# A change to a kernel

A Trainium2 kernel in Tile. Each change is traced through the code before it is run; then its result is given, and at the end why.

## The reference

~~~python
import jax, jax.numpy as jnp
from jax import lax
import numpy as np
D_MODEL = 1024
BATCH = 1
SEQ = 1024
DEPTH = 1
CHUNK = 64
Q_BLOCK = 128
SB_HEADS = 8
SB_HEAD_DIM = 64
SB_WIDTH = SB_HEADS * SB_HEAD_DIM
HG_HEADS = 4
HG_HEAD_DIM = 128
HG_WIDTH = HG_HEADS * HG_HEAD_DIM
N_BRANCH = 2
D_FF = 4 * D_MODEL
IN_COLS = 3 * SB_WIDTH + 4 * HG_WIDTH + N_BRANCH * D_MODEL
EPS = 1e-6
kernel_name = "hybrid_stickbreak_hgrn2_gated_merge"
def rmsnorm(x, g):
    xf = x.astype(jnp.float32)
    y = xf * lax.rsqrt(jnp.mean(xf * xf, axis=-1, keepdims=True) + EPS)
    return y * g.astype(jnp.float32)
def split_heads(t, n_heads):
    b, s, w = t.shape
    return t.reshape(b, s, n_heads, w // n_heads).transpose(0, 2, 1, 3)
def merge_heads(t):
    b, h, s, d = t.shape
    return t.transpose(0, 2, 1, 3).reshape(b, s, h * d)
def stick_breaking_attention(q, k, v):
    b, h, s, dh = q.shape
    nb = s // Q_BLOCK
    scale = dh ** -0.5
    qb = q.reshape(b, h, nb, Q_BLOCK, dh).transpose(2, 0, 1, 3, 4)
    kpos = jnp.arange(s)
    def block(args):
        qi, i = args
        qpos = i * Q_BLOCK + jnp.arange(Q_BLOCK)
        z = jnp.einsum('bhqd,bhkd->bhqk', qi, k) * scale
        mask = kpos[None, :] < qpos[:, None]
        log_beta = jax.nn.log_sigmoid(z)
        log_rem = jnp.where(mask, log_beta - z, 0.0)
        between = lax.cumsum(log_rem, axis=3, reverse=True) - log_rem
        w = jnp.where(mask, jnp.exp(log_beta + between), 0.0)
        return jnp.einsum('bhqk,bhkd->bhqd', w, v)
    out = lax.map(block, (qb, jnp.arange(nb)))
    return out.transpose(1, 2, 0, 3, 4).reshape(b, h, s, dh)
def hgrn2_chunkwise(q, k, v, log_f):
    b, h, s, dk = q.shape
    dv = v.shape[-1]
    nc = s // CHUNK
    def to_chunks(t):
        return t.reshape(b, h, nc, CHUNK, t.shape[-1]).transpose(2, 0, 1, 3, 4)
    qc, kc, vc, gc = to_chunks(q), to_chunks(k), to_chunks(v), to_chunks(log_f)
    causal = jnp.arange(CHUNK)[:, None] >= jnp.arange(CHUNK)[None, :]
    def step(state, inp):
        qi, ki, vi, gi = inp
        bcum = jnp.cumsum(gi, axis=2)
        diff = bcum[:, :, :, None, :] - bcum[:, :, None, :, :]
        decay = jnp.exp(jnp.where(causal[:, :, None], diff, -jnp.inf))
        scores = jnp.einsum('bhtd,bhsd,bhtsd->bhts', qi, ki, decay)
        o = jnp.einsum('bhts,bhse->bhte', scores, vi) \
            + jnp.einsum('bhtd,bhde->bhte', qi * jnp.exp(bcum), state)
        b_last = bcum[:, :, -1:, :]
        k_dec = ki * jnp.exp(b_last - bcum)
        state = jnp.exp(b_last[:, :, 0, :])[..., None] * state \
            + jnp.einsum('bhsd,bhse->bhde', k_dec, vi)
        return state, o
    s0 = jnp.zeros((b, h, dk, dv), jnp.float32)
    _, o = lax.scan(step, s0, (qc, kc, vc, gc))
    return o.transpose(1, 2, 0, 3, 4).reshape(b, h, s, dv)
def hybrid_layer(x, layer, norm1_g, w_in, b_gate, lb_logits, hg_norm_g, w_o_sb, w_o_hg, w_out,
                 norm2_g, w_ff1, w_ff2):
    f32 = jnp.float32
    xn = rmsnorm(x, norm1_g[layer])
    u = xn @ w_in[layer].astype(f32)
    c = np.cumsum([SB_WIDTH, SB_WIDTH, SB_WIDTH, HG_WIDTH, HG_WIDTH, HG_WIDTH, HG_WIDTH, D_MODEL])
    q_sb, k_sb, v_sb, f_raw, i_hg, q_hg, g_hg, gate_sb, gate_hg = jnp.split(u, list(c), axis=-1)
    o_sb = stick_breaking_attention(split_heads(q_sb, SB_HEADS), split_heads(k_sb, SB_HEADS),
                                    split_heads(v_sb, SB_HEADS))
    o_sb = merge_heads(o_sb)
    lb_all = jnp.cumsum(jax.nn.softmax(lb_logits.astype(f32), axis=0), axis=0)
    lb = lb_all[layer]
    sig = jax.nn.sigmoid(f_raw)
    f = lb + (1.0 - lb) * sig
    log_f = jnp.log(f)
    k_hg = (1.0 - lb) * jax.nn.sigmoid(-f_raw)
    o_hg = hgrn2_chunkwise(split_heads(jax.nn.silu(q_hg), HG_HEADS), split_heads(k_hg, HG_HEADS),
                           split_heads(i_hg, HG_HEADS), split_heads(log_f, HG_HEADS))
    o_hg = rmsnorm(o_hg, hg_norm_g[layer].reshape(HG_HEADS, 1, HG_HEAD_DIM))
    o_hg = merge_heads(o_hg) * jax.nn.silu(g_hg)
    bg = b_gate[layer].astype(f32)
    g_a = jax.nn.sigmoid(gate_sb + bg[:D_MODEL])
    g_b = jax.nn.sigmoid(gate_hg + bg[D_MODEL:])
    merged = g_a * (o_sb @ w_o_sb[layer].astype(f32)) + g_b * (o_hg @ w_o_hg[layer].astype(f32))
    h = x.astype(f32) + merged @ w_out[layer].astype(f32)
    hn = rmsnorm(h, norm2_g[layer])
    a = jnp.square(jax.nn.relu(hn @ w_ff1[layer].astype(f32)))
    h = h + a @ w_ff2[layer].astype(f32)
    return h
def setup_inputs(seed: int = 0) -> dict:
    key = jax.random.key(seed)
    ks = jax.random.split(key, 14)
    f32 = jnp.float32
    def nrm(k, shape, fan_in):
        return jax.random.normal(k, shape, f32) * (fan_in ** -0.5)
    return {
        "x": jax.random.normal(ks[0], (BATCH, SEQ, D_MODEL), f32),
        "norm1_g": 1.0 + 0.05 * jax.random.normal(ks[1], (DEPTH, D_MODEL), f32),
        "w_in": nrm(ks[2], (DEPTH, D_MODEL, IN_COLS), D_MODEL),
        "b_gate": 0.05 * jax.random.normal(ks[3], (DEPTH, N_BRANCH * D_MODEL), f32),
        "lb_logits": 0.5 * jax.random.normal(ks[4], (DEPTH + 1, HG_WIDTH), f32),
        "hg_norm_g": 1.0 + 0.05 * jax.random.normal(ks[5], (DEPTH, HG_WIDTH), f32),
        "w_o_sb": nrm(ks[6], (DEPTH, SB_WIDTH, D_MODEL), SB_WIDTH),
        "w_o_hg": nrm(ks[7], (DEPTH, HG_WIDTH, D_MODEL), HG_WIDTH),
        "w_out": nrm(ks[8], (DEPTH, D_MODEL, D_MODEL), D_MODEL),
        "norm2_g": 1.0 + 0.05 * jax.random.normal(ks[9], (DEPTH, D_MODEL), f32),
        "w_ff1": nrm(ks[10], (DEPTH, D_MODEL, D_FF), D_MODEL),
        "w_ff2": nrm(ks[11], (DEPTH, D_FF, D_MODEL), D_FF),
        "final_g": 1.0 + 0.05 * jax.random.normal(ks[12], (D_MODEL,), f32),
    }
def reference(x, norm1_g, w_in, b_gate, lb_logits, hg_norm_g, w_o_sb, w_o_hg, w_out,
              norm2_g, w_ff1, w_ff2, final_g):
    h = x.astype(jnp.float32)
    for layer in range(DEPTH):
        h = hybrid_layer(h, layer, norm1_g, w_in, b_gate, lb_logits, hg_norm_g, w_o_sb, w_o_hg,
                         w_out, norm2_g, w_ff1, w_ff2)
    return rmsnorm(h, final_g).astype(x.dtype)
_drawn_inputs = setup_inputs
def setup_inputs(seed=0):
    import zlib
    import numpy as np
    out = dict(_drawn_inputs(seed))
    spreads = {}
    factors = {'b_gate': 6.422, 'lb_logits': 2.921, 'hg_norm_g': 3.533}
    for name, (base, spread) in spreads.items():
        noise = np.random.default_rng([zlib.crc32(name.encode()), seed]).standard_normal(out[name].shape)
        drawn = base * np.exp(spread * noise) if base else spread * noise
        out[name] = __import__('jax').numpy.asarray(drawn.astype(out[name].dtype))
    for name, factor in factors.items():
        out[name] = (out[name] * factor).astype(out[name].dtype)
    return out
~~~

## The kernel

This version passes the check below. Parts that the changes do not touch are left out, as marked.

~~~python
from collections import deque
from contextlib import ExitStack
import concourse.bass as bass
import concourse.tile as tile
from concourse import mybir
from concourse._compat import with_exitstack
from concourse.masks import make_identity
F32 = mybir.dt.float32
F32R = mybir.dt.float32r
I32 = mybir.dt.int32
U8 = mybir.dt.uint8
AF = mybir.ActivationFunctionType
# ... lines 13 to 17 left out
T = 1024
D = 1024
NT = T // P
# ... lines 21 to 30 left out
C_F, C_I, C_QH, C_GH = 1536, 2048, 2560, 3072
C_GA, C_GB = 3584, 4608
# ... lines 33 to 50 left out
):
# ... lines 52 to 54 left out
    W_IN, W_OSB, W_OHG, W_OUT = w_in[0], w_o_sb[0], w_o_hg[0], w_out[0]
# ... lines 56 to 79 left out
    def after(ins, earlier):
        if earlier is not None and earlier.ins is not ins.ins:
            tc.add_manual_dep(ins.ins, earlier.ins.name, NOSYNC, reason="issue order")
        return ins
    def open_block(name):
# ... lines 85 to 87 left out
        if name == "main":
            lane.ends.append(lane.last)
# ... lines 90 to 92 left out
    def pe(ins):
        lane = lanes[cur[0]]
        for g in lane.gates:
            after(ins, g)
        lane.last = ins
        return ins
# ... lines 99 to 103 left out
    def load(dst, src):
        last_load[0] = after(nc.sync.dma_start(dst, src), last_load[0])
    last_lo, attended, silu = [None], [None], [None]
    turns = {"on": False, "act": None, "dve": None}
    def in_turn(engine, ins):
        if turns["on"]:
            after(ins, turns[engine])
            turns[engine] = ins
        return ins
    hi_behind = [None]
    def hi_copy(dst, src):
        after(in_turn("act", nc.scalar.copy(dst, src)), hi_behind[0])
    def lo_sub(dst, src, hi):
        return in_turn(
# ... lines 118 to 120 left out
    def hi_lo(h, l, src):
        hi_copy(h, src)
        return lo_sub(l, src, h)
# ... lines 124 to 131 left out
        for _ in range(n):
            matmul(warm[:, 0:P], ident, ident, start=True, stop=True)
    keep_warm(10)
    expo = cpool.tile([P, NT], F32, tag="expo", name="expo")
    nc.gpsimd.memset(expo, -0.5)
    xt = []
    def load_x(tb):
        xt.append(slot(f"x{tb}"))
# ... lines 140 to 157 left out
    def turn_vectors(i, j):
        c0, n = (sum(n for _, n in v) for v in (vectors[:i], vectors[i:j]))
# ... lines 160 to 162 left out
        in_turn("dve", nc.vector.tensor_copy(prm[:, c0 : c0 + n], pt[:, :n]))
# ... lines 164 to 198 left out
    last_evac = [None]
    def token_rstd(src, name, scr):
        ssq = small.tile([P, 1], F32, tag="ssq1", name=f"{name}_ss", bufs=4)
        in_turn(
            "act", after(nc.scalar.activation(scr, src, AF.Square, accum_out=ssq), last_evac[0])
# ... lines 204 to 223 left out
    def norm_transpose(acts, half, b0, n, between=None):
# ... lines 225 to 238 left out
        for kt in range(KT):
# ... lines 240 to 246 left out
            in_turn("act", nc.scalar.activation(hi[:, cs], pb, AF.Identity, scale=g))
            in_turn(
# ... lines 249 to 258 left out
    class Quads:
# ... lines 260 to 264 left out
        def fill(self, q, b0, src, name):
            for kp in range(KT // 2):
# ... lines 267 to 277 left out
                last_evac[0] = after(
                    nc.scalar.copy(
                        self.part(self.raw[q, kp], b0, 2), pb.rearrange("p (k t) -> p k t", k=2)
                    ),
                    last_evac[0],
                )
                if q == 0:
                    self.split(1 + kp // 2, kp % 2, self.raw[q, kp], b0, 2)
        def split(self, i, kp, src, pr=0, n=4):
            if (i, kp) not in self.hl:
                self.hl[i, kp] = tuple(slot(f"sq{n_}{i}{kp}", F32R) for n_ in "hl")
            h, l = (self.part(t, pr, n) for t in self.hl[i, kp])
            self.last_lo = hi_lo(h, l, self.part(src, pr, n))
        def sums(self, pr, n, first=True, then=True):
            r = self.raw
            def tt(out, a, b, op):
                after(
# ... lines 295 to 302 left out
            for kp in range(2):
                if pr == 0 and first:
                    self.s1.append(slot(f"sq1{kp}"))
                if first:
# ... lines 307 to 312 left out
        def sum_form(self, i):
# ... lines 314 to 321 left out
            for kp in range(2):
                self.split(i, kp, src[kp])
        def form(self, i, k, c0=0, n=512):
            h, l = self.hl[i, k // 2]
            c = (k % 2) * 512 + c0
            return h[:, c : c + n], l[:, c : c + n]
    class Unit:
        late = False
# ... lines 330 to 338 left out
        def load(self, upto=None):
            self.raw = self.raw or []
            for i, dmas in list(enumerate(self.pieces))[len(self.raw) : upto]:
# ... lines 342 to 344 left out
                    r = wpool.tile([P, 1024], F32, tag="raw", name=f"{self.name}r{i}")
# ... lines 346 to 349 left out
                self.raw.append(r)
        def split(self, upto=None):
            self.load(upto)
            self.hl = self.hl or []
            for i, r in list(enumerate(self.raw))[len(self.hl) : upto]:
                if self.wide:
                    h = slot(f"{self.name}h{i}", F32R)
                    l = slot(f"{self.name}l{i}", F32R)
                else:
                    h = wpool.tile([P, 1024], F32R, tag="whi", name=f"{self.name}h{i}")
                    l = wpool.tile([P, 1024], F32R, tag="wlo", name=f"{self.name}l{i}")
                lo = after(after(hi_lo(h, l, r), last_lo[0]), attended[0])
                if self.name == "wf1":
                    after(lo, silu[0])
                self.hl.append((h, l))
    def cols_unit(name, parts):
        dmas, c = [], 0
        for mat, c0, n in parts:
            dmas.append((c, n, mat[:, c0 : c0 + n].rearrange("(k p) c -> p k c", p=P)))
            c += n
        return Unit(name, [dmas])
    class Stream:
# ... lines 372 to 376 left out
        def add(self, units, body):
            self.jobs.append((units, body))
            return len(self.jobs)
        def _start(self):
            units, body = self.jobs[self.pos]
            for u in units:
                u.split()
            if (self.pos > 0 or self.eager) and not units[-1].late:
                self.prefetch()
            self.gen = body()
        def prefetch(self):
            nxt = []
            for us, _ in self.jobs[self.pos + 1 :]:
                nxt += [u for u in us if u.hl is None]
                if len(nxt) >= 2:
                    break
            if nxt:
                nxt[0].split()
                nxt[0].split_t()
            if len(nxt) > 1:
                nxt[1].load()
# ... lines 398 to 415 left out
    st = Stream()
    def three(ps, wh, wl, xh, xl, first, last, goes_on=False):
        matmul(ps, wh, xh, start=first, stop=False, skip_group_check=goes_on)
        matmul(ps, wh, xl, start=False, stop=False, skip_group_check=goes_on)
        matmul(ps, wl, xh, start=False, stop=last, skip_group_check=goes_on)
    def proj_half(ps, hl, mov, nk, half, wcol=lambda k: k * P, ts=slice(0, 512)):
        wh, wl = hl
        for kt in range(nk):
# ... lines 424 to 426 left out
            if kt % 2 == 1:
                yield
    def proj_jobs(group, acts):
        def body():
            for half in range(2):
                for name, unit, ep in group:
                    ps = bank(f"{name}_{half}")
                    yield from proj_half(ps, unit.hl[0], acts.mov, KT, half)
                    ep(ps, half)
        return st.add([u for _, u, _ in group], body)
    def token_steps(name, unit, acts, tbs, epilogue, lo_last=False):
        for tb in tbs:
            ps = bank(f"{name}_{tb}")[:, 0:256]
            for lo in (False, True) if lo_last else (None,):
                for kt in range(KT):
                    sh, sl = acts.stat(kt, tb)
                    wh, wl = unit.hl[kt // 4]
                    cs = slice((kt % 4) * 256, (kt % 4 + 1) * 256)
                    if lo is None:
                        three(ps, sh, sl, wh[:, cs], wl[:, cs], kt == 0, kt == KT - 1)
                        if kt == 3:
                            yield
                    elif lo:
                        matmul(ps, sh, wl[:, cs], start=False, stop=kt == KT - 1)
                    else:
                        matmul(ps, sh, wh[:, cs], start=kt == 0, stop=False)
                        matmul(ps, sl, wh[:, cs], start=False, stop=False)
                if lo is False:
                    yield
            epilogue(ps, tb)
            yield
    def wide_unit(name, mat, c0):
        return Unit(
            name,
            [
                [
                    (
                        0,
                        256,
                        mat[k * 512 : (k + 1) * 512, c0 : c0 + 256].rearrange(
# ... lines 467 to 474 left out
    xn = Acts("xn")
    def norm1(tbs):
        for tb in tbs:
            t = xt[tb]
            r = token_rstd(t, f"n1_{tb}", slot(f"n1scr{tb}"))
            in_turn(
# ... lines 481 to 484 left out
    def v_epilogue(quad):
        def ep(ps, tb):
# ... lines 487 to 490 left out
            hi_lo(V[:, tb % 2, :, 0, :], V[:, tb % 2, :, 1, :], src)
        return ep
# ... lines 493 to 495 left out
    def qk_epilogue(h):
        def ep(ps, half):
# ... lines 498 to 507 left out
        return ep
    def v_unit(quad):
        return wide_unit(f"wv{quad}", W_IN, C_V + quad * 256)
    def v_job(quad):
        unit = v_unit(quad)
        return st.add(
            [unit], lambda: token_steps(f"pjv{quad}", unit, xn, range(NT), v_epilogue(quad))
# ... lines 515 to 518 left out
    def first_job():
        name, u_qk, ep = qk_item(0)
        u_v = v_unit(0)
        def body():
            v_ep = v_epilogue(0)
            for half, parts in enumerate((((0, 2), (2, 2)), ((0, 4),))):
                ps = bank(f"{name}_{half}")
                for b0, n in parts:
                    ts = slice(b0 * P, (b0 + n) * P)
                    yield from proj_half(ps[:, ts], u_qk.hl[0], xn.mov, KT, half, ts=ts)
                    if b0 + n == 4:
                        ep(ps, half)
                    if half == 0 and b0 > 0:
                        st.prefetch()
                    tb = 4 * half + b0
                    yield from token_steps("pjv0", u_v, xn, range(tb, tb + n), v_ep, tb == 0)
        return st.add([u_qk], body), u_qk, u_v
    j_first, u_qk0, u_v0 = first_job()
    j_qk = {0: j_first}
    for h in range(1, NHS):
        j_qk[h] = proj_jobs([qk_item(h)], xn)
# ... lines 540 to 544 left out
    lastsel, turn_lo = [None], [None]
    def scores(h, qb):
# ... lines 547 to 551 left out
        for s0 in range(0, nk, step):
# ... lines 553 to 555 left out
            for i, Q in enumerate((QH, QL)):
# ... lines 557 to 563 left out
            c0, e = int(s0 == 0), m - (s0 + m == nk)
            nc.scalar.activation(
                rm[:, s0 + c0 - 1 : s0 + m - 1], z[:, c0:m], AF.Sigmoid, scale=-0.125
            )
            nc.scalar.activation(bt[:, s0 : s0 + e], z[:, :e], AF.Sigmoid, scale=0.125)
# ... lines 569 to 573 left out
    def weights(h, qb):
        nk = (qb + 1) * P
        bt, rm = zs[h, qb]
        cut = qb == NT - 1
        parts = ((512, nk - 1), (0, 512)) if cut else ((0, nk - 1),)
        for i, (a, b) in enumerate(parts):
# ... lines 580 to 588 left out
            if i == 1 or (qb == 5 and h in (2,)):
                after(sc, turn_lo[0])
            m = mul(bt[:, a:b], bt[:, a:b], rm[:, a:b])
            if qb == 5:
                after(m, turn_lo[0])
    def turn(h, qb, between):
# ... lines 595 to 610 left out
        if par == 0:
            for t in tiles[-1]:
                after(nc.gpsimd.memset(t[:, (nkb - 1) % 4, qs].bitcast(F32), 0.0), lastsel[0])
        order = list(enumerate(tiles))
        for i, (th, tl) in order[::-1] if qb == NT - 1 else order:
# ... lines 616 to 618 left out
            if qb == NT - 1 and i == 0:
# ... lines 620 to 625 left out
            turn_lo[0] = hi_lo(
# ... lines 627 to 630 left out
    def values(h, qc):
# ... lines 632 to 649 left out
        nc.scalar.copy(tmp[r : r + DHS, :], po[other : other + DHS, :])
# ... lines 651 to 662 left out
    def f_epilogue(h):
        def ep(ps, half):
            pp, k = hg_slot(h, "pp", half), hg_slot(h, "k", half)
            nc.scalar.activation(k, ps, AF.Sigmoid, scale=-1.0)
# ... lines 667 to 671 left out
                out=pp,
                in0=pp,
                scalar1=oml[:, h : h + 1],
                scalar2=lb[:, h : h + 1],
                op0=ALU.mult,
                op1=ALU.add,
            )
        return ep
    def i_job(h):
        unit = wide_unit(f"wi{h}", W_IN, C_I + h * P)
        def ep(ps, tb):
            for j in range(2):
# ... lines 684 to 690 stand in the diff
            nc.scalar.activation(t, ps, AF.Sigmoid)
            silu[0] = mul(t, ps, t)
        return ep
    j_hg = {}
    def hg_jobs(h):
        for key, c0, ep in (
            ("f", C_F, f_epilogue(h)),
            ("q", C_QH, silu_epilogue(h, "q")),
            ("g", C_GH, silu_epilogue(h, "g")),
        ):
            if key == "g" and h % 2 == 0:
                i_job(h)
            u = cols_unit(f"w{key}{h}", [(W_IN, c0 + h * P, P)])
            j_hg[h] = proj_jobs([(f"pj{key}{h}", u, ep)], xn)
# ... lines 705 to 708 left out
    def make_masks():
# ... lines 710 to 716 left out
        def add_mask(l, m_if):
# ... lines 718 to 724 left out
            masks.append(m)
# ... lines 726 to 735 left out
    def hg_levels(h):
        dec, k, q = (hg[h, n] for n in ("pp", "k", "q"))
        sc = hg[h, "sc"] = slot(f"sc{h}")
        def scores_of(name):
            open_block("main")
            banks = []
            for half in range(2):
                S = bank(f"{name}_{half}")
                for c in range(4):
                    cs = slice((4 * half + c) * P, (4 * half + c + 1) * P)
                    matmul(S[:, c * P : (c + 1) * P], k[:, cs], q[:, cs], start=True, stop=True)
                banks.append(S)
            return banks
        def pairs_of(name, n, *products):
# ... lines 750 to 756 stand in the diff
            open_block("main")
            banks = []
            for c0 in range(0, n, 512):
                S = bank(f"{name}_{c0}")
                matmul(S, ones, h_[:, c0 : c0 + 512], start=True, stop=False)
                matmul(S, ones, l_[:, c0 : c0 + 512], start=False, stop=True)
                banks.append(S)
            return banks
        def blocks_of(t, H):
            return t.rearrange("p (n two h) -> p n two h", two=2, h=H)
        def lay(mask, S, H):
            right = sc.rearrange("p (c n two h) -> p c n two h", c=NT, two=2, h=H)[:, :, :, 1]
            m = blocks_of(mask, H)[:, :, 1].unsqueeze(1).to_broadcast([P, NT, P // (2 * H), H])
            nc.vector.copy_predicated(
                right, m, S.rearrange("p (c n h) -> p c n h", c=NT, h=H)
            )
        pairs = pairs_of(f"sd{h}", T, (k, q, 0))
        for _, cs in halves():
            mul(q[:, cs], q[:, cs], dec[:, cs])
        yield
        for l in range(7):
            H = 1 << l
# ... lines 779 to 795 left out
            else:
                open_block("main")
                S = bank(f"sl{h}_{l}")
                for i, s0 in enumerate(c * P + b for c in range(NT) for b in blocks):
# ... lines 800 to 806 left out
            for half_, cs in halves():
                kv, qv, dv = (blocks_of(t[:, cs], H) for t in (k, q, dec))
                left, right = (dv[:, :, i, H - 1 : H] for i in range(2))
                mul(kv[:, :, 0, :], kv[:, :, 0, :], right.to_broadcast([P, n, H]))
                mul(qv[:, :, 1, :], qv[:, :, 1, :], left.to_broadcast([P, n, H]))
                hg_level[0] = mul(right, right, left)
# ... lines 813 to 817 left out
            elif l == 2:
                for m, S in zip(masks[-2:], sums):
# ... lines 820 to 827 left out
            else:
                for i, b in enumerate(blocks):
                    src = S[0:H].rearrange("p (c b t) -> p c b t", c=NT, t=H)[:, :, i, :]
                    nc.scalar.copy(chunks(sc)[b : b + H, :, b + H : b + 2 * H], src)
            yield
    def hg_tail(h):
        dec, k, q, g, v, sc = (hg.pop((h, n)) for n in ("pp", "k", "q", "g", "v", "sc"))
        fc = small.tile([P, NT], F32, tag="fc", name=f"fc{h}")
# ... lines 836 to 838 left out
        for half in range(2):
# ... lines 840 to 844 left out
            nc.scalar.copy(ktk[:, half * 512 : half * 512 + n * P], pk[:, : n * P])
        yield
# ... lines 847 to 868 left out
        yield
        ons = []
        for half in range(2):
# ... lines 872 to 874 left out
            on = slot_n(f"hon{h}_{half}", 512)
# ... lines 876 to 881 left out
            for j in range(4):
                js = slice(j * P, (j + 1) * P)
                nc.scalar.activation(on[:, js], po[:, js], AF.Square, accum_out=ssq[:, j : j + 1])
            rstd = inv_rms(ssq, 4, 1.0 / P, f"hn{h}_{half}")
            mul(chunks(on), chunks(po), rstd.unsqueeze(2).to_broadcast([P, 4, P]))
            ons.append(on)
            yield
        for half, cs in halves():
# ... lines 890 to 902 left out
            yield
        ohg[h] = g
    class Split:
# ... lines 906 to 908 left out
        def put(self, i, src, behind=None):
            h, l = slot(f"{self.name}h{i}", F32R), slot(f"{self.name}l{i}", F32R)
            after(hi_lo(h, l, src), behind)
# ... lines 912 to 925 left out
    def add(out, a, b):
        return nc.vector.tensor_tensor(out=out, in0=a, in1=b, op=ALU.add)
# ... lines 928 to 937 left out
    def out_weight_sums():
# ... lines 939 to 941 left out
        for op, ways in ((ALU.bypass, plain), (ALU.add, summed)):
            for i, src in ways:
                for r in range(4):
                    rs = slice(r * P, (r + 1) * P)
                    after(nc.gpsimd.dma_start(tw[i][rs], src[rs], accum_op=op), lastsel[0])
                    yield
    def gate_bias(which, cb):
        return prm[:, BG + which * KT + cb : BG + which * KT + cb + 1]
    def gate_cols(which, cb):
        c0 = (C_GA, C_GB)[which] + cb * P
        return slice(c0, c0 + P)
    class RawUnit(Unit):
        late = True
# ... lines 955 to 960 left out
        def split(self):
            if self.hl is not None:
                return
            self.load()
            ra, rb = self.raw
            h, l = (
                wpool.tile([P, 1024], F32R, tag=t, name=f"{self.name}{t}") for t in ("whi", "wlo")
            )
            hi_lo(h, l, ra)
            sub(rb, ra, rb)
            sub(rb[:, 512:], rb[:, 512:], rb[:, 0:512])
            self.hl = [(h, l)]
        def split_t(self):
            if len(self.hl) == 1:
                t = slot(f"{self.name}t", F32R)
                self.hl.append((t[:, 0:512], t[:, 512:]))
                hi_lo(*self.hl[1], self.raw[1][:, 512:])
    raw_units = [RawUnit(cb) for cb in range(KT)]
    def raw_job(cb):
        u = raw_units[cb]
        def steps_of(ps, wt, w0, half_, k0, start):
            wh, wl = u.hl[wt]
            for k in range(4):
                c = (w0 + k) * P
                xh, xl = xn.mov(k0 + k, half_)
# ... lines 986 to 988 left out
                if k % 2 == 1:
                    yield
        def body():
            p1, p14, g1 = (half(f"{n}_{cb}") for n in ("p1", "p14", "g1"))
            ps, p4 = bank(f"pga{cb}"), bank(f"pgq{cb}")
            if cb >= 6:
                load_g1(cb - 6)
            yield from steps_of(ps, 0, 0, 0, 0, True)
            hi_behind[0] = nc.scalar.copy(p1, ps)
            nc.scalar.dma_start(pd[cb][:, 0, :], p1)
            if cb == 0:
                u.split_t()
            st.prefetch()
            hi_behind[0] = None
            yield from steps_of(p4, 1, 0, 1, 4, True)
            add(p14, p1, p4)
            if cb == 3 or cb == KT - 1:
                whole_input(1, int(cb == KT - 1))
            nc.gpsimd.dma_start(pd[cb][:, 1, :], p14)
            yield from steps_of(ps, 0, 4, 0, 4, False)
            nc.scalar.activation(g1, ps, AF.Sigmoid, bias=gate_bias(0, cb))
            nc.scalar.dma_start(gd[cb], g1)
            if cb >= 4:
                a_sb.put(cb - 4, osb[cb - 4])
        return st.add([u], body)
# ... lines 1014 to 1019 left out
    def whole_input(i, j):
        for kp in range(2):
            h, l = (t.bitcast(F32) for t in xn.t[i, 2 * j + kp])
            nc.gpsimd.dma_start(l, h, accum_op=ALU.add)
            whole[i, j, kp] = l
    def sum_forms():
        raw = whole
        def split(m, kp, src):
            forms[m, kp] = tuple(slot(f"gs{n}{m}{kp}", F32R) for n in "hl")
            hi_lo(*forms[m, kp], src)
        for j in range(2):
            whole_input(0, j)
        yield from range(WAIT)
        s1, s2 = {}, {}
        for kp in range(2):
            s1[kp], s2[kp] = slot(f"gs1{kp}"), slot(f"gs2{kp}")
            ins = add(s1[kp], raw[1, 0, kp], raw[1, 1, kp])
            if kp == 0:
                after(ins, hg_sum[0])
            yield
            sub(s2[kp], s1[kp], raw[0, 0, kp])
            yield
            split(6, kp, s2[kp])
            yield
        for kp in range(2):
            split(5, kp, s1[kp])
            yield
        for kp in range(2):
            s3 = slot(f"gs3{kp}")
            sub(s3, raw[0, 0, kp], raw[1, 0, kp])
            yield
            split(7, kp, s3)
            yield
        gp[0].load()
        gp[0].load_sums()
        for kp in range(2):
            s4 = slot(f"gs4{kp}")
            sub(s4, raw[0, 1, kp], s2[kp])
            yield
            split(3, kp, s4)
            yield
        yield from range(4)
        gp[0].split()
    def sb_job(cp):
        src = W_OSB[:, cp * 256 : (cp + 1) * 256].rearrange("(k p) c -> p k c", p=P)
        unit = Unit(f"wo0{cp}", [[(0, 256, src)]])
        def body():
            if cp == 0:
                side.append(sum_forms())
            for j in range(2):
                cb = 2 * cp + j
                if 1 < cb + 1 < KT:
                    load_g1(cb + 1)
                g1 = g1r[cb]
                for i, cs in halves():
                    ps = bank(f"pys{cb}_{i}")
                    for _ in proj_half(
                        ps, unit.hl[0], a_sb.mov, 4, i, lambda k: k * 256 + j * P
                    ):
                        next(side[0], None)
                        yield
                    if i == 0:
                        mul(g1, ps, g1)
                        nc.gpsimd.dma_start(yd[cb][:, i, :], g1)
                    else:
                        y = half(f"ys{cb}")
                        nc.scalar.copy(y, ps)
                        nc.scalar.dma_start(yd[cb][:, i, :], y)
        return st.add([unit], body)
    j_raw = []
    hg_jobs(1)
    j_raw.append(raw_job(0))
    hg_jobs(2)
    j_raw.append(raw_job(1))
    j_raw.append(raw_job(2))
# ... lines 1095 to 1097 left out
    class GatePair:
# ... lines 1099 to 1103 left out
                wpool.tile([P, 1024], F32, tag="raw", name=f"wg{cb}r{i}") for i in range(2)
# ... lines 1105 to 1122 left out
        def split(self, behind=None):
            cb = self.cb
            r0, r1 = self.raw
            s0, s1 = slice(0, 512), slice(512, 1024)
            sub(r0[:, s0], r0[:, s1], r0[:, s0])
            sub(r1[:, s0], r1[:, s1], r0[:, s0])
            h, l = (
                wpool.tile([P, 1024], F32R, tag=t, name=f"{t}g{cb}") for t in ("whi", "wlo")
            )
            after(hi_lo(h, l, r1), behind)
            self.w = {6: (h[:, s0], l[:, s0]), 3: (h[:, s1], l[:, s1])}
            sub(r0[:, s1], r1[:, s1], r0[:, s1])
            h, l = (slot(f"tg{n}{cb}", F32R) for n in "hl")
            after(hi_lo(h, l, r0), behind)
            self.w.update({5: (h[:, s0], l[:, s0]), 7: (h[:, s1], l[:, s1])})
            h, l = (half(f"wo{n}{cb}", F32R) for n in "hl")
            hi_lo(h, l, self.wo)
            self.hg = h, l
        def product(self, i, ps, start):
            open_block("fill")
            wh, wl = self.w[i]
            for k in range(4):
                c = k % 2 * 512
                xh, xl = (t[:, c : c + 512] for t in forms[i, k // 2])
                ws = slice(k * P, (k + 1) * P)
                three(ps, wh[:, ws], wl[:, ws], xh, xl, start and k == 0, k == 3, True)
# ... lines 1149 to 1152 left out
                pass
            return ps
        def gate(self, t, which):
            nc.scalar.activation(t, t, AF.Sigmoid, bias=gate_bias(which, self.cb))
        def x6(self):
            self.X = bank(f"gX{self.cb}")
            self.product(6, self.X, True)
            self.u2 = half(f"gu{self.cb}")
            self.u2_sum = add(self.u2, self.p[:, 0:512], self.X)
        def y5(self):
            self.Y = bank(f"gY{self.cb}")
            self.product(5, self.Y, True)
# ... lines 1165 to 1172 stand in the diff
        def late_half(self):
            ps = self.hg_product(1)
            p1, p14, y = self.p[:, 0:512], self.p[:, 512:1024], self.y[:, 512:1024]
            mul(y, y, p14)
            mul(p1, p1, ps)
            add(y, y, p1)
            self.out(1, y)
        def y3(self):
            self.product(3, self.Y, False)
            add(self.u2, self.u2, self.Y)
            self.gate(self.u2, 1)
        def early_half(self):
# ... lines 1185 to 1189 left out
        def out(self, i, y):
            kp, j = self.cb // 2, self.cb % 2
            if i == 0:
                if (0, kp) not in mgs.t:
                    mgs.make(0, kp)
                hi_lo(*(t[:, j * 512 : (j + 1) * 512] for t in mgs.t[0, kp]), y)
# ... lines 1196 to 1215 left out
    def gates():
        for v, n, m in zip(gates_in, gates_in[1:] + [None], gates_in[2:] + [None] * 2):
            v.x6()
            v.y5()
            if n:
                n.split(v.u2_sum)
# ... lines 1222 to 1224 left out
            else:
                out_form["11"].split()
# ... lines 1227 to 1230 left out
    hres = []
# ... lines 1232 to 1234 left out
    def norm2_token(tb):
        hsrc[tb] = slot(f"hn{tb}")
        parts = 2 if tb == NT - 1 else 1
        cuts = [slice(i * D // parts, (i + 1) * D // parts) for i in range(parts)]
        sums = []
        for i, cs in enumerate(cuts):
            ssq = small.tile([P, 1], F32, tag="ssq1", name=f"n2_{tb}_ss{i}", bufs=4)
            after(
                nc.scalar.activation(
                    hsrc[tb][:, cs], hres[tb][:, cs], AF.Square, accum_out=ssq
                ),
                last_evac[0],
            )
            sums.append(ssq)
        r = inv_rms(sums, 1, 1.0 / D, f"n2_{tb}")
        yield
        for cs in cuts:
            turn_dve(
                nc.vector.scalar_tensor_tensor(
                    out=hsrc[tb][:, cs], in0=hres[tb][:, cs], scalar=r, in1=g2b[0][:, cs],
                    op0=ALU.mult, op1=ALU.mult,
                )
            )
        hd[tb] = dram(f"hd{tb}", [P, D])
        after(nc.gpsimd.dma_start(hd[tb], hres[tb]), last_power[0])
    def out_unit(name, src):
        pieces = [src[i * 256 : (i + 1) * 256, :].rearrange("(k p) c -> p k c", p=P) for i in range(2)]
# ... lines 1262 to 1279 stand in the diff
            c = k % 2 * 512
            sh, sl = (t[:, c + tb * P : c + (tb + 1) * P] for t in merged[a][k // 2])
            wh, wl = (t[:, c : c + 512] for t in out_form[w].hl[k // 2])
            three(ps, sh, sl, wh, wl, start and k == 0, k == 3, True)
    def rows(tb):
        return slice((tb + 4) % NT * P, ((tb + 4) % NT + 1) * P)
    left, right = slice(0, 512), slice(512, 1024)
    oW, oX, oY = {}, {}, {}
    def turn_dve(ins):
        in_turn("dve", ins)
    def out_start():
        merged["11"] = [mgs.t[0, kp] for kp in range(2)]
        merged["12"] = [mgs.t[0, kp] for kp in range(2, 4)]
        for tb in range(NT):
            hres.append(slot(f"h{tb}"))
        for tb in range(4):
            load(hres[4 + tb], X[rows(4 + tb), :])
            if tb == 0:
# ... lines 1298 to 1311 stand in the diff
            turn_dve(add(h, h, oW[tb]))
            if tb == 0:
                out_operands(["3"])
            if tb == 1:
                out_operands(m=["3"])
        for tb in range(4):
            oX[tb] = bank(f"pwX{tb}")
            out_product(oX[tb], "2", "2", tb, True)
            h = hres[4 + tb][:, right]
            turn_dve(sub(h, h, oX[tb]))
            nc.gpsimd.dma_start(hres[tb], X[rows(tb), :], accum_op=ALU.add)
            if tb == 0:
                out_operands(["4"])
            if tb == 1:
                out_operands(m=["a"])
        for tb in range(4):
            out_product(oX[tb], "3", "3", tb, False)
            h = hres[tb][:, right]
            turn_dve(sub(h, h, oX[tb]))
            if tb == 0:
                out_operands(["1"])
            if tb == 1:
                out_operands(m=["1"])
            if tb > 1:
                pairs[tb - 2].load()
        for tb in range(4):
            u = pairs[tb % 2]
            (u.split if tb < 2 else u.sums)()
            out_product(oX[tb], "a", "4", tb, False)
            h = hres[tb][:, left]
            turn_dve(add(h, h, oX[tb]))
            if tb == 2:
                out_operands(["22"])
            if tb == 3:
                out_operands(m=["4"])
    def out_block_done(tb):
# ... lines 1348 to 1352 left out
        h = hres[tb][:, right]
# ... lines 1354 to 1359 left out
    class UpPair:
        def __init__(self, j):
            self.j = j
        def load(self):
            self.raw = []
            for i in range(2):
# ... lines 1366 to 1368 left out
                    r = wpool.tile([P, 1024], F32, tag="raw", name=f"w1_{self.j}r{i}")
# ... lines 1370 to 1372 left out
                self.raw.append(r)
        def split(self):
            j = self.j
            r0, r1 = self.raw
            if j == 3:
                c_ = slot(f"b11{j}", F32R).rearrange("p (n k c) -> p n k c", n=2, k=4)
                c_h, c_l = c_[:, 0], c_[:, 1]
            else:
                c_h, c_l = (
                    half(f"b11{n}{j}", F32R).rearrange("p (k c) -> p k c", k=4) for n in "hl"
                )
            hi_lo(c_h, c_l, r0[:, :, 0:P])
            d_h, d_l = (
                wpool.tile([P, 1024], F32R, tag=t, name=f"{t}u{j}").rearrange(
                    "p (k c) -> p k c", k=4
                )
                for t in ("whi", "wlo")
            )
            hi_lo(d_h, d_l, r1)
            self.w = {
                1: (c_h, c_l),
                2: (d_h[:, :, 0:P], d_l[:, :, 0:P]),
                3: (d_h[:, :, P:], d_l[:, :, P:]),
            }
# ... lines 1397 to 1403 left out
        def sum_hi(self, i):
# ... lines 1405 to 1410 left out
            return nc.scalar.copy(h, self.raw[i])
# ... lines 1412 to 1417 left out
        def product(self, i, ps, start, stop=False, c0=0, n=512, ks=range(4)):
            open_block("fill")
            wh, wl = self.w[i]
            for k in ks:
                xh, xl = hn.form(i, k, c0, n)
                three(
                    ps[:, c0 : c0 + n], wh[:, k], wl[:, k], xh, xl, start and k == 0, k == 3, True
                )
        def put(self, m, t, n=1):
            dst = ad[self.j // 2][:, m - 1 : m - 1 + n, self.j % 2, :]
            nc.sync.dma_start(dst, t.rearrange("p (m t) -> p m t", m=n))
        def w1(self, c0=0, n=512):
            if c0 == 0:
                self.W = bank(f"pW{self.j}")
                self.p1 = half(f"p1_{self.j}")
            self.product(1, self.W, True, False, c0, n)
            last_evac[0] = nc.scalar.copy(self.p1[:, c0 : c0 + n], self.W[:, c0 : c0 + n])
        def w2(self, c0=0, n=512, ks=range(4)):
            self.product(2, self.W, False, True, c0, n, ks)
            if c0 + n == 512:
                self.a11 = half(f"a11_{self.j}")
                relu_square(self.a11, self.W)
                self.put(3, self.a11)
        def x6(self):
            self.X = bank(f"pX{self.j}")
            self.product(6, self.X, True)
            self.u2 = half(f"u2_{self.j}")
            add(self.u2, self.p1, self.X)
        def y5(self):
            self.Y = bank(f"pY{self.j}")
            self.product(5, self.Y, True)
        def x7(self):
            self.product(7, self.X, False)
            self.a22 = half(f"a22_{self.j}")
            add(self.a22, self.p1, self.X)
            add(self.a22, self.a22, self.Y)
            relu_square(self.a22, self.a22)
            self.put(4, self.a22)
        def x4(self):
            self.product(4, self.X, False, True)
            add(self.p1, self.p1, self.X)
            self.s12 = slot(f"s12_{self.j}")
            add(self.s12[:, 0:512], self.a11, self.a22)
            relu_square(self.p1, self.p1)
        def x4_end(self):
            add(self.s12[:, 512:1024], self.p1, self.a22)
            self.put(1, self.s12, 2)
            sub(self.p1, self.p1, self.a11)
            self.put(6, self.p1)
        def y3(self):
            self.product(3, self.Y, False, True)
            add(self.u2, self.u2, self.Y)
# ... lines 1470 to 1477 left out
    def prepare(j):
        if j < NPAIR:
            u = pairs[j]
            u.load()
            u.split()
# ... lines 1483 to 1485 left out
    def mlp_up():
# ... lines 1487 to 1492 left out
        u.w1()
# ... lines 1494 to 1501 left out
        for j in range(3, NPAIR):
            o, v = pairs[j - 1], pairs[j]
            prepare(j + 1)
            v.w1()
# ... lines 1506 to 1538 left out
    def half_ssq(tb, n):
        ssq = small.tile([P, 1], F32, tag=f"fss{n}", name=f"fss{tb}_{n}", bufs=8)
        scr = half(f"fsc{tb}_{n}")
        nc.scalar.activation(
            scr, hres[tb][:, n * 512 : (n + 1) * 512], AF.Square, accum_out=ssq
# ... lines 1544 to 1553 left out
    def finish_tokens(tb, earlier=None):
# ... lines 1555 to 1557 left out
        parts = 2 if tb == NT - 1 else 1
# ... lines 1559 to 1562 left out
        ):
            if tb % 2 == 1 and n == 0:
                nc.scalar.mul(y[:, cs], hres[tb][:, cs], r)
            else:
                after(
                    nc.vector.scalar_tensor_tensor(
                        out=y[:, cs], in0=hres[tb][:, cs], scalar=r, in1=gfb[0][:, cs],
# ... lines 1570 to 1573 left out
            q = nc.gpsimd if tb % 2 == 0 else nc.scalar if tb == NT - 1 and n == 0 else nc.sync
# ... lines 1575 to 1586 left out
        s_, raw = {}, {}
        for m, b0, b1, _ in GROUPS[gi]:
# ... lines 1589 to 1592 left out
                    t = wpool.tile([P, 1024], F32, tag="raw", name=f"w2_{i}{q}")
# ... lines 1594 to 1604 left out
    def down_split(i):
# ... lines 1606 to 1608 left out
        s_, raw = din.pop(i)
        ops[i] = []
        for n_, (m, b0, b1, sign) in enumerate(GROUPS[gi]):
# ... lines 1612 to 1623 left out
            hi_lo(th, tl, src)
            sh, sl = (two_rows(slot(f"s{n}{tag}", F32R)) for n in "hl")
            hi_lo(sh, sl, s_[m])
            ops[i].append((m, sh, sl, th, tl))
# ... lines 1628 to 1637 left out
    def land(m, tb):
        for q, sign in LANDS[m]:
            h = hres[2 * tb + int(q[0]) - 1]
            cs = slice((int(q[1]) - 1) * 512, int(q[1]) * 512)
            ins = (add if sign > 0 else sub)(h[:, cs], h[:, cs], pmb[m, tb])
        return ins
    def mlp_down():
        for i, (gi, c) in enumerate(steps):
# ... lines 1646 to 1656 left out
            else:
# ... lines 1658 to 1664 left out
                finish_tokens(NT - 1)
            if i < NT - 1:
                for tb in (0, 1) if i == 0 else (i + 1,):
                    hres[tb] = slot(f"hb{tb}")
                    load(hres[tb], hd[in_half(tb)])
# ... lines 1670 to 1672 left out
            if last and c < 4:
# ... lines 1674 to 1677 left out
                mul(hres[2 * c + 1][:, 0:512], hres[2 * c + 1][:, 0:512], gfb[0][:, 0:512])
    for tb in (0, 1):
# ... lines 1680 to 1686 left out
    for tb in range(3, NT):
        load_x(tb)
    load_vectors(1, 6)
    turns["on"] = True
    norm1((0, 1))
    turn_vectors(0, 1)
    u_qk0.split()
    open_block("main")
    keep_warm(3)
    norm_transpose(xn, 0, 0, 2, lambda: keep_warm(2))
    st.advance(4, 1)
    u_v0.split()
    norm1((2, 3))
    st.advance(3, 1)
    norm_transpose(xn, 0, 2, 2)
    st.advance(5, 1)
    norm1(range(4, NT))
    st.advance(4, 1)
    norm_transpose(xn, 1, 0, 4)
    turns["on"] = False
    turn_vectors(1, 6)
    lower_bounds()
    st.advance(11, j_qk[0])
    scores(*items[0])
    weights(*items[0])
    st.advance(1, j_qk[0])
    scores(*items[1])
    st.finish(j_qk[0])
# ... lines 1715 to 1719 left out
    for i, it in enumerate(items):
        if i + 1 < len(items):
            weights(*items[i + 1])
        if i + 2 < len(items):
            st.finish(j_qk[items[min(i + 4, len(items) - 1)][0]])
# ... lines 1725 to 1728 left out
        st.advance(want - done, j_hg[1])
        done = want
        before = ready.popleft() if ready else None
# ... lines 1732 to 1735 left out
        if i == len(items) - 2:
            attended[0] = turn_lo[0]
        if it[1] != NT - 1:
            between()
        if r:
            ready.append(r)
# ... lines 1742 to 1744 left out
    st.finish(j_hg[0])
    FILL = (3.75, 3.3, 2.8, 2.6, 3)
    owed = 0.0
    for h in range(NHG + 1):
# ... lines 1749 to 1752 left out
        while going:
            going = False
            for g in (lev, tail):
                if next(g, StopIteration) is not StopIteration:
                    going = True
                    owed += FILL[h]
                    st.advance(int(owed), upto)
                    owed -= int(owed)
        if h + 1 < NHG:
            st.finish(j_hg[h + 1])
# ... lines 1763 to 1765 left out
    st.finish(j_sb[3])
    gates_in[1].load()
    gates()
    first = pairs[:2]
    turns["on"], turns["act"], turns["dve"] = True, None, None
    out_start()
    g2b[0] = slot("g2b")
    load(g2b[0], norm2_g[0].partition_broadcast(P))
    sides = {}
    def norm_from(tb):
        sides[tb] = norm2_token(tb)
        next(sides[tb])
    def norm_to(tb):
        for _ in sides[tb]:
            pass
    for tb in range(NT):
        out_block_done(tb)
        norm_from(tb)
# ... lines 1784 to 1794 stand in the diff
    hn.fill(1, 2, hsrc, "hn")
    first[0].w2()
    first[1].w2()
    for u in first:
        last_evac[0] = after(u.sum_hi(1), last_evac[0])
    hn.sums(2, 2, then=False)
    first[0].sum_lo(1)
    hn.sum_form(6)
    after(first[1].sum_lo(1), hn.last_lo)
    for u in first:
        u.x6()
    first[0].sum_split(0)
    hn.sum_form(5)
    first[1].sum_hi(0)
    after(first[1].sum_lo(0), hn.last_lo)
    for u in first:
        u.y5()
    hn.sum_form(7)
    for u in first:
        u.x7()
    hn.sums(0, 4, first=False)
    hn.sum_form(4)
    pairs[2].split()
# ... lines 1818 to 1826 left out
def kernel(**inputs):
# ... lines 1828 to 1834 left out
    for name in _INS:
        a = _np.ascontiguousarray(inputs[name])
        arrays[f"in_{name}_dram"] = a
        args.append(
            nc.dram_tensor(
# ... lines 1840 to 1842 left out
    for i, (shape, dtype) in enumerate(_OUTS):
        dt = _mybir.dt.from_np(_np.dtype(dtype))
        args.append(nc.dram_tensor(f"out_{i}_dram", shape, dt, kind="ExternalOutput").ap())
# ... lines 1846 to 1850 left out
~~~

## The check

Each version is built for the chip and then run in the instruction-level simulator with its race detector on. The run must end, and the outputs must be finite and agree with the reference within bounds. A version can fail by a data race, a semaphore race, a deadlock, NaN or inf, wrong values, a read of memory that it has not written, or a refusal by the build. The simulator fills memory that was never written with NaN and refuses most reads of bytes that still belong to an earlier tile. Tile gives a tile its slot at its first write; tiles of one tag take their slots in the order in which the code first writes them, while other ready work may be reordered; a deadlock over slots is found when the kernel is built.

## Change 1, to the kernel above

~~~diff
--- before.py
+++ after.py
@@ -684,7 +684,13 @@
                 if tb == 0:
                     hg[h + j, "v"] = slot(f"v{h + j}")
                 nc.scalar.copy(hg[h + j, "v"][:, tb * P : (tb + 1) * P], ps[:, j * P : (j + 1) * P])
-        return st.add([unit], lambda: token_steps(f"pji{h}", unit, xn, range(NT), ep))
+        unit.late = h == 0
+        def body():
+            for i, _ in enumerate(token_steps(f"pji{h}", unit, xn, range(NT), ep)):
+                yield
+                if unit.late and i == 3:
+                    st.prefetch()
+        return st.add([unit], body)
     def silu_epilogue(h, key):
         def ep(ps, half):
             t = hg_slot(h, key, half)
@@ -750,7 +756,7 @@
             t, h_, l_ = (slot_n(f"{name}_{x}", n, d) for x, d in zip("xhl", (F32, F32R, F32R)))
             for (a, b, w), (i, cs) in zip(products, halves()):
                 mul(t[:, cs].rearrange("p (n c) -> p n c", c=w) if w else t[:, 0:n], a, b)
-            after(hi_lo(h_, l_, t), attended[0] if "sd0" in name else None)
+            after(hi_lo(h_, l_, t), turn_lo[0] if "sd0" in name else None)
             return name, n, h_, l_
         def sums_of(pairs):
             name, n, h_, l_ = pairs
@@ -1165,8 +1171,8 @@
         def x7(self):
             self.product(7, self.X, False)
             p1, p14 = self.p[:, 0:512], self.p[:, 512:1024]
+            add(p1, p1, self.Y)
             add(p1, p1, self.X)
-            add(p1, p1, self.Y)
             add(p14, p14, self.X)
             self.gate(p1, 1)
             self.gate(p14, 0)
@@ -1262,18 +1268,25 @@
         return Unit(f"wout{name}", [[(0, 512, t)] for t in pieces], wide=True)
     out_form = {"11": out_unit("11", out_block(0, 0))}
     merged = {}
-    def out_operands(w=(), m=(), raw=()):
+    def out_operands(w=(), m=(), behind=False):
         for n in w:
             out_form[n] = out_unit(n, tw[int(n)] if len(n) == 1 else out_block(int(n[0]) - 1, int(n[1]) - 1))
             out_form[n].split()
         for n in m:
             merged[n] = []
+            raw = []
             for kp in range(2):
                 r = slot(f"m{n}r{kp}")
                 load(r.rearrange("p (k t) -> p k t", k=2), fd[n][kp])
                 h, l = slot(f"m{n}h{kp}", F32R), slot(f"m{n}l{kp}", F32R)
-                hi_lo(h, l, r)
                 merged[n].append((h, l))
+                raw.append(r)
+            def split(n=n, raw=raw):
+                for (h, l), r in zip(merged[n], raw):
+                    hi_lo(h, l, r)
+            if behind:
+                return split
+            split()
     def out_product(ps, a, w, tb, start):
         open_block("fill")
         for k in range(4):
@@ -1298,14 +1311,18 @@
                 out_operands(["21"])
             oW[tb] = bank(f"pwW{tb}")
             out_product(oW[tb], "11", "11", tb, True)
-            nc.scalar.activation(hres[tb][:, right], oW[tb], AF.Identity, scale=-1.0)
-            nc.scalar.copy(hres[tb][:, left], oW[tb])
+            for ins in (
+                nc.scalar.activation(hres[tb][:, right], oW[tb], AF.Identity, scale=-1.0),
+                nc.scalar.copy(hres[tb][:, left], oW[tb]),
+            ):
+                in_turn("act", ins)
             h = hres[4 + tb][:, right]
             turn_dve(sub(h, h, oW[tb]))
             if tb == 0:
                 out_operands(["2"])
             if tb == 1:
-                out_operands(m=["2"])
+                m2 = out_operands(m=["2"], behind=True)
+        m2()
         for tb in range(4):
             out_product(oW[tb], "12", "21", tb, False)
             h = hres[4 + tb][:, left]
@@ -1784,11 +1801,14 @@
         if tb > 0:
             norm_to(tb - 1)
         if tb in (4, 6):
+            turns["on"] = tb == 4
             hn.fill(0, tb - 4, hsrc, "hn")
+            turns["on"] = True
     turns["on"] = False
     pairs[2].load()
+    first[0].w1(0, 256)
     hn.fill(1, 0, hsrc, "hn")
-    first[0].w1()
+    first[0].w1(256, 256)
     norm_to(NT - 1)
     first[1].w1()
     hn.sums(0, 2, then=False)
~~~

### Trace

1. Hunks in order.
 - `i_job`: sets `unit.late` for h=0 and calls `st.prefetch()` after the fourth yield; touches wpool tags `raw`, `whi`, `wlo` and the slots.
 - `pairs_of`: the NoSync edge of the `sd0` low half moves from `attended[0]` to `turn_lo[0]`.
 - `x7`: Y is added to `p1` before X.
 - `out_operands`: both raw loads come first, then the splits; `behind=True` returns the splits as a closure.
 - `out_start`: two evacuations of `oW[tb]` join the ACT turn chain; the m="2" split moves behind the tb loop.
 - Norm2 loop: turns are off during the fill at tb=6.
 - Tail: `first[0].w1()` becomes `w1(0, 256)` before `hn.fill(1, 0)` and `w1(256, 256)` after it; touches PSUM bank `pW0` and `p1_0`.

2. `i_job(0)`. Could the next job's weights be missing? `_start` splits any unit of its own job with `u.split()`, and `split` only visits pieces beyond `len(self.hl)`. `token_steps` yields twice for each tb (once at kt == 3, once after the epilogue), so 16 times over eight tbs; index 3 comes after tb=1. `if unit.late and i == 3:` therefore fires once, in the middle of the job, as `raw_job` also calls `st.prefetch()` from inside its body. For h=2 `late` is False and `_start` prefetches. The call is later, never absent. This closes.

3. `sd0`. Could the new edge point forward or be None? `turn_lo[0]` is assigned in `turn` by `turn_lo[0] = hi_lo(`, and whatever it holds when `pairs_of` runs was traced earlier. `after` skips None. A backward NoSync edge makes no cycle by itself, slot waits aside. The data dependence of `h_` and `l_` on `t` stays with Tile. Closed.

4. `x7`. Is Y complete and not yet altered? `y5` opens Y and sums product 5. `y3` adds product 3 into Y later and remains traced after `x7`: the old code read Y in `x7` too, and both adds stay inside the same method. p1 + Y + X equals p1 + X + Y up to rounding. X and Y are separate `bank` tiles, and each VectorE add takes one PSUM input. Nothing is lost here.

5. `out_operands`. For m="3", the first writes were r0, h0, l0, r1, h1, l1; now r0, r1, h0, l0, h1, l1. Peak of live slots: r0, r1, h0, l0 are four; once l0 is written r0 goes, then r1, h0, l0, h1, l1 are five. The old order also reached five. For m="2", r0 and r1 are loaded at tb=1, hres[2] and hres[3] take slots at their evacuations, and h and l are first written at `m2()`. By then every matmul on `merged["11"]` and `out_form["11"]` has been traced, so their releases depend on earlier instructions only. At hres[3] two m2 tiles are live instead of four. No slot shortage follows from the reordering.

 Is the closure bound to the right tiles? `def split(n=n, raw=raw)` fixes both, and `merged[n]` has two pairs. The first reader is `out_product(oX[tb], "2", "2", tb, True)`, traced after `m2()`. The writers precede the reader.

6. ACT chain. `in_turn("act", ins)` runs over the activation, then the copy. The hi copies of "21" and "2" are already in this chain through `hi_copy`. Each new edge goes from an earlier traced ACT instruction to a later one, so the chain cannot close on itself. The evacuation of tb=1 waits for the hi copies of "2", which wait for loads on sync; those loads need nothing that is traced after them among the printed lines. Slower perhaps, but legal.

7. Turns off at tb=6. `turns["on"] = tb == 4` drops order edges only; `last_evac` still chains the fill copies, and the data dependences are Tile's. Both fills have q == 0 and write parts 0:256 and 256:512 of the same `hl` tiles. Fine.

8. `w1(0, 256)` operands. `form(1, k, 0, 256)` reads columns 0:256 of each 512 block of `hl[1, k // 2]`; `fill(0, 0)` split those at tb=4. `w1(256, 256)` reads 256:512, split by `fill(0, 2)` at tb=6. Both are written before the reads. `self.W` and `self.p1` are made when `c0 == 0` and reused at c0=256.

9. The bank itself. `product(1, self.W, True, False, c0, n)` ends in `three(ps[:, c0 : c0 + n], ..., start and k == 0, k == 3, True)`.
 - First call: k=0, first matmul has start=True on columns 0:256; eleven more add. Columns 0:256 hold product 1 with bits set. `last_evac[0] = nc.scalar.copy(self.p1[:, 0:256], ...)` saves a copy.
 - Second call: k=0, first matmul has start=True on columns 256:512. The bank is [128, 512] fp32, 2 KiB for each partition, so both halves are in one bank and the same four quadrants.

 Does that start touch columns 0:256? The Trainium skill's PSUM page says a first matmul clears the written bits of the whole 2 KiB bank on the quadrants written, whatever part it writes, and leaves the data. So after the second call columns 0:256 still hold product 1, with the bits clear; columns 256:512 have bits set.

10. Is a later add made on columns 0:256? `first[0].w2()` runs after `hn.fill(1, 2, ...)`: `self.product(2, self.W, False, True, c0, n, ks)` with c0=0, n=512. Its k=0 first matmul has start=False over 0:512. Per the same page it adds where the bit is set (256:512) and overwrites where it is clear (0:256). Product 1 is lost for the 256 tokens of columns 0:256; the other eleven matmuls add to product 2 alone. The argument True for `skip_group_check` is passed, so a group check is not expected to stop this.

 Could anything restore it? `p1` keeps the right product 1, but `relu_square(self.a11, self.W)` reads W directly. So `a11` in columns 0:256 is the squared relu of product 2 only. It goes out by `self.put(3, self.a11)` and into `s12` and `self.p1 - self.a11`. Half of one block of pair 0's activations is wrong by order one, and the values are finite.

11. Was the old form safe? The old `w1()` had one start over 0:512, then product 2 added. `first[1].w1()` still does. In `first_job` two column parts share a bank too, but each part is complete before the next starts and nothing adds to it afterwards. Only the changed pair is continued after a neighbour's start. The helper `matmul` is left out; by its name and arguments it hands the start flag on.

12. Weighing. The hunks of steps 2 to 7 close. The loss in step 10 does not depend on the schedule: matmuls on W land in issue order, and the second start lies between the first group and `w2`. No race or uninitialised read comes before it, as the bytes are written and ordered. The forecast is a run that ends with finite outputs that disagree with the reference.

Verdict before the run: it gives wrong values (chance of passing: 8 in 100).

### Result

The version gave wrong values.

~~~text
output 0 (1, 1024, 1024): relative error 4.273e-02 (under 2e-2 is asked for); farthest at (0, 536, 21): 0.7475228905677795 for 0.2279232144355774
~~~

## Why change 1 failed

Another version passed the same check. Against the failing version:

~~~diff
--- before.py
+++ after.py
@@ -1447,8 +1447,9 @@
             if c0 == 0:
                 self.W = bank(f"pW{self.j}")
                 self.p1 = half(f"p1_{self.j}")
-            self.product(1, self.W, True, False, c0, n)
-            last_evac[0] = nc.scalar.copy(self.p1[:, c0 : c0 + n], self.W[:, c0 : c0 + n])
+            self.product(1, self.W, c0 == 0, False, c0, n)
+            if c0 + n == 512:
+                last_evac[0] = nc.scalar.copy(self.p1, self.W)
         def w2(self, c0=0, n=512, ks=range(4)):
             self.product(2, self.W, False, True, c0, n, ks)
             if c0 + n == 512:
~~~

The hunk that splits `first[0].w1()` into `first[0].w1(0, 256)` and `first[0].w1(256, 256)` causes it, together with `self.product(1, self.W, True, False, c0, n)` in `w1`. The kernel before the change has that line too, but there `first[0].w1()` called it once over all 512 columns.

Both halves of `pW0` lie in one 2 KiB bank: 512 fp32 columns. The second call's `start` clears the written bits of the whole bank and leaves the data. Columns 0:256 keep product 1 with clear bits. `first[0].w2()` then runs with start False over 0:512: it overwrites columns 0:256 at its first matmul and adds only in 256:512. `relu_square(self.a11, self.W)` therefore reads product 2 alone for 256 tokens. The farthest error, token 536, fits: `rows(0)` is 512 to 639.

The repair's `c0 == 0` leaves the first half's start as the only one. The second half finds its bits clear, overwrites, and nothing of the first half is cleared. That cures it. Moving the copy to the end is not what removes the fault, since `p1` was already right.

The rule comes from the skill's PSUM page, measured on trn2. A chip would get the same wrong sums with no error. Not run on a chip.

The trace in hindsight. The forecast was right, and by the true cause. Steps 9 and 10 decided it: the second start clears the bits of columns 0:256, and `w2` overwrites them. Recounted: 4 k times 3 matmuls is 12, so one start and eleven more; the 16 yields of step 2 and the five live tiles of step 5 also hold. Step 4 leaned on the order of `x7` and `y3` in partly left-out `gates`, and steps 9 to 11 on the bodies of `matmul` and `relu_square`, which are left out. The result settles that the start flag reaches the matmul. The repaired version keeps the hunks of steps 2 to 7 and passes, so those closures stand for the check.

To carry over. When a matmul group over a PSUM bank is cut into column parts that are continued later, check that only the first matmul in that bank and its quadrants carries the start flag, because each start clears the written bits of the other parts.
